# Start-up of the first two weight units: finer split of the first quarter's loads, hi/lo conversion and waits, plus warm-up matmuls on TensorE

A Trainium2 kernel in raw Bass, reviewed for correctness before it was run.

## The reference

~~~python
import math
import jax, jax.numpy as jnp
from jax import lax
import numpy as np
D_MODEL = 2048
BATCH = 1
SEQ = 512
DEPTH = 1
DEC_BATCH = 8
DEC_SEQ = 16
PAST_LEN = 128
CHUNK = 64
SSM_WIDTH = D_MODEL // 2
SSM_GROUP = 16
SSM_GROUPS = SSM_WIDTH // SSM_GROUP
SSM_STATE = 64
HEAD_DIM = 64
N_HEADS = (D_MODEL // 2) // HEAD_DIM
N_KV_HEADS = max(1, N_HEADS // 8)
GQA_GROUP = N_HEADS // N_KV_HEADS
ATTN_WIDTH = N_HEADS * HEAD_DIM
KV_WIDTH = N_KV_HEADS * HEAD_DIM
WINDOW = 128
BAND_CHUNKS = -(-WINDOW // CHUNK)
SCALE = HEAD_DIM ** -0.5
N_BUCKETS = 32
MAX_DISTANCE = 128
EPS = 1e-6
IN_WIDTH = 2 * SSM_WIDTH + 2 * ATTN_WIDTH + 2 * KV_WIDTH + 2 * D_MODEL
SPLITS = (SSM_WIDTH,
          2 * SSM_WIDTH,
          2 * SSM_WIDTH + ATTN_WIDTH,
          2 * SSM_WIDTH + ATTN_WIDTH + KV_WIDTH,
          2 * SSM_WIDTH + ATTN_WIDTH + 2 * KV_WIDTH,
          2 * SSM_WIDTH + 2 * ATTN_WIDTH + 2 * KV_WIDTH,
          2 * SSM_WIDTH + 2 * ATTN_WIDTH + 2 * KV_WIDTH + D_MODEL)
kernel_name = "hybrid_s5_swa_sink_stream_step"
def _rmsnorm(x, g):
    xf = x.astype(jnp.float32)
    y = xf * lax.rsqrt(jnp.mean(xf * xf, axis=-1, keepdims=True) + EPS) * g.astype(jnp.float32)
    return y.astype(x.dtype)
def _t5_bucket(rel):
    half = N_BUCKETS // 2
    n = -rel
    ret = jnp.where(n < 0, half, 0)
    n = jnp.abs(n)
    max_exact = half // 2
    nf = jnp.maximum(n, 1).astype(jnp.float32)
    large = max_exact + (jnp.log(nf / max_exact) / math.log(MAX_DISTANCE / max_exact)
                         * (half - max_exact)).astype(jnp.int32)
    large = jnp.minimum(large, half - 1)
    return ret + jnp.where(n < max_exact, n, large)
def _rel_bias(rel, table):
    b = table.astype(jnp.float32)[_t5_bucket(rel)]
    b = jnp.moveaxis(b, -1, 0)
    return b.reshape(N_KV_HEADS, GQA_GROUP, rel.shape[0], rel.shape[1])
def _sink_softmax(s, sinks):
    sk = sinks.astype(jnp.float32).reshape(N_KV_HEADS, GQA_GROUP, 1, 1)
    m = jnp.maximum(jnp.max(s, axis=-1, keepdims=True), sk)
    e = jnp.exp(s - m)
    return e / (jnp.sum(e, axis=-1, keepdims=True) + jnp.exp(sk - m))
def _mixer_inputs(x, norm_gain, w_in, q_gain, k_gain):
    B, L = x.shape[0], x.shape[1]
    h = _rmsnorm(x, norm_gain) @ w_in
    u, z_a, q, k, v, z_b, g_a, g_b = jnp.split(h, SPLITS, axis=-1)
    q = _rmsnorm(q.reshape(B, L, N_HEADS, HEAD_DIM), q_gain)
    k = _rmsnorm(k.reshape(B, L, N_KV_HEADS, HEAD_DIM), k_gain)
    v = v.reshape(B, L, N_KV_HEADS, HEAD_DIM)
    return u, z_a, q, k, v, z_b, g_a, g_b
def _discretize(a_re, a_im, log_dt, b_re, b_im):
    a_re = a_re.astype(jnp.float32)
    a_im = a_im.astype(jnp.float32)
    b_re = b_re.astype(jnp.float32)
    b_im = b_im.astype(jnp.float32)
    dt = jnp.exp(log_dt.astype(jnp.float32))[:, None]
    mag = jnp.exp(a_re * dt)
    ang = a_im * dt
    lam_re = mag * jnp.cos(ang)
    lam_im = mag * jnp.sin(ang)
    den = a_re * a_re + a_im * a_im
    cr = ((lam_re - 1.0) * a_re + lam_im * a_im) / den
    ci = (lam_im * a_re - (lam_re - 1.0) * a_im) / den
    bb_re = cr[..., None] * b_re - ci[..., None] * b_im
    bb_im = cr[..., None] * b_im + ci[..., None] * b_re
    return lam_re, lam_im, bb_re, bb_im
def _combine(e1, e2):
    a1r, a1i, b1r, b1i = e1
    a2r, a2i, b2r, b2i = e2
    return (a2r * a1r - a2i * a1i,
            a2r * a1i + a2i * a1r,
            a2r * b1r - a2i * b1i + b2r,
            a2r * b1i + a2i * b1r + b2i)
def _s5(u, h0_re, h0_im, lam_re, lam_im, bb_re, bb_im, c_re, c_im, d_skip):
    B, L = u.shape[0], u.shape[1]
    uf = u.astype(jnp.float32).reshape(B, L, SSM_GROUPS, SSM_GROUP)
    bu_re = jnp.einsum('blgc,gpc->blgp', uf, bb_re)
    bu_im = jnp.einsum('blgc,gpc->blgp', uf, bb_im)
    a_re = jnp.broadcast_to(lam_re, (1, L, SSM_GROUPS, SSM_STATE))
    a_im = jnp.broadcast_to(lam_im, (1, L, SSM_GROUPS, SSM_STATE))
    acum_re, acum_im, h_re, h_im = lax.associative_scan(_combine, (a_re, a_im, bu_re, bu_im), axis=1)
    if h0_re is not None:
        h0r = h0_re.astype(jnp.float32)[:, None]
        h0i = h0_im.astype(jnp.float32)[:, None]
        h_re, h_im = (h_re + acum_re * h0r - acum_im * h0i,
                      h_im + acum_re * h0i + acum_im * h0r)
    y = (jnp.einsum('blgp,gcp->blgc', h_re, c_re.astype(jnp.float32))
         - jnp.einsum('blgp,gcp->blgc', h_im, c_im.astype(jnp.float32)))
    y = y.reshape(B, L, SSM_WIDTH) + d_skip.astype(jnp.float32) * u.astype(jnp.float32)
    return y.astype(u.dtype), h_re[:, -1], h_im[:, -1]
def _band_attention(q, k, v, rel_table, sinks):
    B, L = q.shape[0], q.shape[1]
    nc = L // CHUNK
    span = (BAND_CHUNKS + 1) * CHUNK
    qb = q.reshape(B, nc, CHUNK, N_KV_HEADS, GQA_GROUP, HEAD_DIM)
    def band(t):
        tc = t.reshape(B, nc, CHUNK, N_KV_HEADS, HEAD_DIM)
        tp = jnp.concatenate([jnp.zeros((B, BAND_CHUNKS) + tc.shape[2:], t.dtype), tc], axis=1)
        return jnp.concatenate([tp[:, j:j + nc] for j in range(BAND_CHUNKS + 1)], axis=2)
    kb, vb = band(k), band(v)
    s = jnp.einsum('bnqhgd,bnshd->bnhgqs', qb, kb).astype(jnp.float32) * SCALE
    q_off = jnp.arange(CHUNK)
    s_off = jnp.arange(span)
    rel = s_off[None, :] - BAND_CHUNKS * CHUNK - q_off[:, None]
    s = s + _rel_bias(rel, rel_table)
    key_chunk = jnp.arange(nc)[:, None] - BAND_CHUNKS + s_off[None, :] // CHUNK
    s = jnp.where((key_chunk >= 0)[None, :, None, None, None, :], s, -jnp.inf)
    p = _sink_softmax(s, sinks)
    o = jnp.einsum('bnhgqs,bnshd->bnqhgd', p.astype(vb.dtype), vb)
    return o.reshape(B, L, ATTN_WIDTH)
def _cached_attention(q, k, v, cache_k, cache_v, rel_table, sinks):
    Bd, T = q.shape[0], q.shape[1]
    R = cache_k.shape[1]
    kk = jnp.concatenate([cache_k.astype(k.dtype), k], axis=1)
    vv = jnp.concatenate([cache_v.astype(v.dtype), v], axis=1)
    qg = q.reshape(Bd, T, N_KV_HEADS, GQA_GROUP, HEAD_DIM)
    s = jnp.einsum('bqhgd,bshd->bhgqs', qg, kk).astype(jnp.float32) * SCALE
    rel = jnp.arange(R + T)[None, :] - R - jnp.arange(T)[:, None]
    s = s + _rel_bias(rel, rel_table)
    p = _sink_softmax(s, sinks)
    o = jnp.einsum('bhgqs,bshd->bqhgd', p.astype(vv.dtype), vv)
    return o.reshape(Bd, T, ATTN_WIDTH)
def _merge(x, y_ssm, z_a, o_attn, z_b, g_a, g_b, w_glu, b_glu, w_out_a, w_out_b, w_o):
    g = jax.nn.gelu(y_ssm, approximate=False)
    br_a = g * jax.nn.sigmoid(g @ w_glu + b_glu) * jax.nn.silu(z_a)
    br_b = o_attn * jax.nn.silu(z_b)
    mixed = jax.nn.sigmoid(g_a) * (br_a @ w_out_a) + jax.nn.sigmoid(g_b) * (br_b @ w_out_b)
    return x + mixed @ w_o
def setup_inputs(seed: int = 0) -> dict:
    key = jax.random.key(seed)
    ks = jax.random.split(key, 26)
    f32 = jnp.float32
    n = lambda k, s: jax.random.normal(k, s, f32)
    rows = min(WINDOW, PAST_LEN)
    return {
        "x_prompt": n(ks[0], (BATCH, SEQ, D_MODEL)),
        "x_sample": n(ks[1], (DEC_BATCH, DEC_SEQ, D_MODEL)),
        "cache_k": n(ks[2], (DEPTH, DEC_BATCH, rows, N_KV_HEADS, HEAD_DIM)),
        "cache_v": n(ks[3], (DEPTH, DEC_BATCH, rows, N_KV_HEADS, HEAD_DIM)),
        "state_ssm_re": 0.5 * n(ks[4], (DEPTH, DEC_BATCH, SSM_GROUPS, SSM_STATE)),
        "state_ssm_im": 0.5 * n(ks[5], (DEPTH, DEC_BATCH, SSM_GROUPS, SSM_STATE)),
        "norm_gain": 1.0 + 0.01 * n(ks[6], (DEPTH, D_MODEL)),
        "w_in": n(ks[7], (DEPTH, D_MODEL, IN_WIDTH)) * D_MODEL ** -0.5,
        "ssm_a_re": -0.5 + 0.01 * n(ks[8], (DEPTH, SSM_GROUPS, SSM_STATE)),
        "ssm_a_im": math.pi * jnp.arange(SSM_STATE, dtype=f32) + 0.01 * n(ks[9], (DEPTH, SSM_GROUPS, SSM_STATE)),
        "ssm_log_dt": jax.random.uniform(ks[10], (DEPTH, SSM_GROUPS), f32, math.log(1e-3), math.log(1e-1)),
        "ssm_b_re": n(ks[11], (DEPTH, SSM_GROUPS, SSM_STATE, SSM_GROUP)) * (2 * SSM_GROUP) ** -0.5,
        "ssm_b_im": n(ks[12], (DEPTH, SSM_GROUPS, SSM_STATE, SSM_GROUP)) * (2 * SSM_GROUP) ** -0.5,
        "ssm_c_re": n(ks[13], (DEPTH, SSM_GROUPS, SSM_GROUP, SSM_STATE)) * SSM_STATE ** -0.5,
        "ssm_c_im": n(ks[14], (DEPTH, SSM_GROUPS, SSM_GROUP, SSM_STATE)) * SSM_STATE ** -0.5,
        "ssm_d": n(ks[15], (DEPTH, SSM_WIDTH)),
        "w_glu": n(ks[16], (DEPTH, SSM_WIDTH, SSM_WIDTH)) * SSM_WIDTH ** -0.5,
        "b_glu": 0.01 * n(ks[17], (DEPTH, SSM_WIDTH)),
        "q_gain": 1.0 + 0.01 * n(ks[18], (DEPTH, HEAD_DIM)),
        "k_gain": 1.0 + 0.01 * n(ks[19], (DEPTH, HEAD_DIM)),
        "attn_sinks": n(ks[20], (DEPTH, N_HEADS)),
        "rel_bias": 0.5 * n(ks[21], (N_BUCKETS, N_HEADS)),
        "w_out_a": n(ks[22], (DEPTH, SSM_WIDTH, D_MODEL)) * SSM_WIDTH ** -0.5,
        "w_out_b": n(ks[23], (DEPTH, ATTN_WIDTH, D_MODEL)) * ATTN_WIDTH ** -0.5,
        "w_o": n(ks[24], (DEPTH, D_MODEL, D_MODEL)) * D_MODEL ** -0.5,
    }
def reference(x_prompt, x_sample, cache_k, cache_v, state_ssm_re, state_ssm_im,
              norm_gain, w_in, ssm_a_re, ssm_a_im, ssm_log_dt, ssm_b_re, ssm_b_im,
              ssm_c_re, ssm_c_im, ssm_d, w_glu, b_glu, q_gain, k_gain, attn_sinks,
              rel_bias, w_out_a, w_out_b, w_o):
    y_p, y_s = x_prompt, x_sample
    p_re, p_im, p_k, p_v = [], [], [], []
    s_re, s_im, s_k, s_v = [], [], [], []
    for l in range(DEPTH):
        lam_re, lam_im, bb_re, bb_im = _discretize(ssm_a_re[l], ssm_a_im[l], ssm_log_dt[l],
                                                   ssm_b_re[l], ssm_b_im[l])
        u, z_a, q, k, v, z_b, g_a, g_b = _mixer_inputs(y_p, norm_gain[l], w_in[l], q_gain[l], k_gain[l])
        y_ssm, h_re, h_im = _s5(u, None, None, lam_re, lam_im, bb_re, bb_im,
                                ssm_c_re[l], ssm_c_im[l], ssm_d[l])
        o = _band_attention(q, k, v, rel_bias, attn_sinks[l])
        y_p = _merge(y_p, y_ssm, z_a, o, z_b, g_a, g_b, w_glu[l], b_glu[l], w_out_a[l], w_out_b[l], w_o[l])
        keep = min(WINDOW, k.shape[1])
        p_re.append(h_re)
        p_im.append(h_im)
        p_k.append(k[:, -keep:])
        p_v.append(v[:, -keep:])
        u, z_a, q, k, v, z_b, g_a, g_b = _mixer_inputs(y_s, norm_gain[l], w_in[l], q_gain[l], k_gain[l])
        y_ssm, h_re, h_im = _s5(u, state_ssm_re[l], state_ssm_im[l], lam_re, lam_im, bb_re, bb_im,
                                ssm_c_re[l], ssm_c_im[l], ssm_d[l])
        o = _cached_attention(q, k, v, cache_k[l], cache_v[l], rel_bias, attn_sinks[l])
        y_s = _merge(y_s, y_ssm, z_a, o, z_b, g_a, g_b, w_glu[l], b_glu[l], w_out_a[l], w_out_b[l], w_o[l])
        s_re.append(h_re)
        s_im.append(h_im)
        s_k.append(k)
        s_v.append(v)
    prompt_ssm_re = jnp.stack(p_re)
    prompt_ssm_im = jnp.stack(p_im)
    prompt_k = jnp.stack(p_k)
    prompt_v = jnp.stack(p_v)
    sample_ssm_re = jnp.stack(s_re)
    sample_ssm_im = jnp.stack(s_im)
    sample_k = jnp.stack(s_k)
    sample_v = jnp.stack(s_v)
    return (y_p, y_s, prompt_ssm_re, prompt_ssm_im, prompt_k, prompt_v,
            sample_ssm_re, sample_ssm_im, sample_k, sample_v)
_drawn_inputs = setup_inputs
def setup_inputs(seed=0):
    import zlib
    import numpy as np
    out = dict(_drawn_inputs(seed))
    spreads = {}
    factors = {'norm_gain': 5.43,
     'ssm_a_re': 16.326,
     'b_glu': 64.0,
     'q_gain': 8.0,
     'k_gain': 5.497,
     'attn_sinks': 64.0,
     'rel_bias': 3.012,
     'cache_k': 3.414,
     'cache_v': 8.0}
    for name, (base, spread) in spreads.items():
        noise = np.random.default_rng([zlib.crc32(name.encode()), seed]).standard_normal(out[name].shape)
        drawn = base * np.exp(spread * noise) if base else spread * noise
        out[name] = __import__('jax').numpy.asarray(drawn.astype(out[name].dtype))
    for name, factor in factors.items():
        out[name] = (out[name] * factor).astype(out[name].dtype)
    return out
~~~

## The kernel before

This version passed the check below.

Parts that the change does not touch are left out, as marked.

~~~python
from contextlib import ExitStack
import concourse.bass as bass
from concourse import mybir
F32 = mybir.dt.float32
F32R = mybir.dt.float32r
ALU = mybir.AluOpType
ACT = mybir.ActivationFunctionType
AX = mybir.AxisListType
ds = bass.ds
P = 128
D = 2048
KT = D // P
PROMPT, SB, ST = 512, 8, 16
TOK = PROMPT + SB * ST
HALF = TOK // 2
TT = TOK // P
WB = 512
W = 1024
HT = W // P
GROUPS, CH, NS = 64, 16, 64
PAIRS = GROUPS // 2
STEP = 8
NCH = TOK // STEP
PCH = PROMPT // STEP
BLK = 8
HD, QC, BAND, PAD = 64, 64, 192, 128
SKEYS = PAD + ST
KVW = PAD + TOK
SCALE = HD ** -0.5
EPS = 1e-6
RELW = 256
MASK = -1e30
N_UNITS = 102
U_K, U_V, U_Q, U_Z, U_G, U_GLU, U_OUT, U_WO = 8, 9, 10, 18, 34, 66, 70, 86
TWO_PI = 6.283185307179586
ROUND = 12582912.0
PI_IN = 3.1415925
SBUF0 = 16512
C_AT = (8, 11, 13, 16)
NTOK = 10
NGRP = 42
SQ_LAG = 8
SSM_BANK = (6, 7, 5, 6)
KV_BANK = (0, 1, 4, 2, 3)
BRB_AT = ((), (), (0, 1), (2, 3), (4, 5), (6, 7), (), ())
class Steps:
    def __init__(self, eng, sem):
        self.eng, self.sem, self.base, self.n = eng, sem, 0, 0
    def inc(self, ins):
        ins.then_inc(self.sem, 1)
        self.n += 1
    def wait(self):
        self.eng.wait_ge(self.sem, self.base + self.n)
    def loop(self, i, per):
        self.start = self.base + self.n
        self.base, self.n, self.per = self.start + i * per, 0, per
    def end(self, count):
        assert self.n == self.per, (self.n, self.per)
        self.base, self.n = self.start + self.per * count, 0
def build(nc, xT, gain, wts, cst, onehot, rel_tab, sinks, sinks_s, a_re, a_im, log_dt, b_re, b_im, c_re, c_im,
          dskip, states, bglu, qg, kg, ckT, cv,
          x_tok, y_tok, h_prompt, h_sample, k_out, v_out):
    ctx = ExitStack()
    def dram(name, shape):
        return nc.dram_tensor(name, shape, F32, kind="Internal").ap()
    u_scr = dram("u_scr", (HT, P, TOK))
    q_scr = dram("q_scr", (16, HD, TOK))
    k_scr = dram("k_scr", (2, HD, KVW))
    v_scr = dram("v_scr", (KVW, P))
    f_scr = dram("f_scr", (16, QC, RELW))
    b_scr = dram("b_scr", (P, PAIRS, 2, P))
    c_scr = dram("c_scr", (2, NS, GROUPS, P))
    m_scr = dram("m_scr", (GROUPS, CH, P))
    z_scr = dram("z_scr", (16, P, TOK))
    g_scr = dram("g_scr", (32, P, PROMPT))
    gs_scr = dram("gs_scr", (P, 8 * WB))
# ... lines 77 to 80 left out
    X, M, R, T, E, S = 0, 20480, 30720, 43008, 48128, 50688
# ... lines 82 to 96 left out
    o_in = [at(f"o_in{i}", (M + 7680, T + 2560)[i], [P, 4, TOK]) for i in range(2)]
    x_raw = at("x_raw", M, [P, KT, TOK])
    u_raw = [at(f"u_raw{i}", (E + 1280, S + 1152)[i], [P, TOK]) for i in range(2)]
    u_out = [at(f"u_out{i}", M + (6912, 9344)[i], [P, TOK]) for i in range(2)]
# ... lines 101 to 107 left out
    U = at("U", M, [P, GROUPS, NCH])
    Bst = [at(f"Bst{i}", M + 5120 + 2048 * i, [P, BLK, 2, P]) for i in range(2)]
    H = at("H", M + 5120, [P, PAIRS, 2, NCH])
# ... lines 111 to 127 left out
    Ust = at("Ust", M + 4480, [P, 8, NCH])
    raw = [at(f"raw{i}", R + 2048 * i, [P, D]) for i in range(2)]
    w_hi = [at(f"w_hi{i}", R + 4096 + 4096 * i, [P, D], F32R) for i in range(2)]
    w_lo = [at(f"w_lo{i}", R + 6144 + 4096 * i, [P, D], F32R) for i in range(2)]
    sq = [at(f"sq{i}", T + 640 * i, [P, TOK]) for i in range(2)]
# ... lines 133 to 141 left out
    V = at("V", T, [P, PAIRS, 2, NCH])
# ... lines 143 to 145 left out
    G = [at(f"G{i}", (T, M + 5120)[i], [P, 4, TOK]) for i in range(2)]
# ... lines 147 to 184 left out
    fsb = at("fsb", E + 2184, [16, RELW])
    ones = at("ones", E, [P, P])
    kvb = at("kvb", E + 1280, [P, TT, 2 * P])
    q_tok = [at(f"q_tok{i}", (E, T + 2560)[i], [P, TT, WB]) for i in range(2)]
# ... lines 189 to 191 left out
    with ctx:
        def sem(name):
            return ctx.enter_context(nc.semaphore(name))
        ps = ctx.enter_context(nc.psum_tensor("ps", [P, 8, 512], F32))
        x_loaded = [sem(f"x_loaded{k}") for k in range(KT)]
        gain_loaded, small_loaded = sem("gain_loaded"), sem("small_loaded")
        ssm_loaded = sem("ssm_loaded")
        w_loaded = [sem(f"w_loaded{p}") for p in range(2)]
        w_hi_done, w_split = sem("w_hi_done"), sem("w_split")
        part_loaded, part_hi, part_split = [sem(f"part_loaded{c}") for c in range(12)], sem("part_hi"), sem("part_split")
        part_used = sem("part_used")
        u_first = sem("u_first")
# ... lines 204 to 208 left out
        dve_step = sem("dve_step")
        prep = sem("prep")
        par_dve, par_act = sem("par_dve"), sem("par_act")
        mats_ready = sem("mats_ready")
# ... lines 213 to 253 left out
        def quarter(q):
            return slice(4 * P * q, 4 * P * (q + 1))
        def halves(t):
            return t.rearrange("p (h n) -> p h n", h=2)
        def tiles(*parts):
            return [t[:, k, :] for t in parts for k in range(t.shape[1])]
        x_tiles = tiles(x_hi), tiles(x_lo)
        g_tiles = tiles(g_hi), tiles(g_lo)
        bra_tiles = tiles(bra_hi), tiles(bra_lo)
        brb_tiles = tiles(brb_hi), tiles(*brb_lo)
        mix_tiles = tiles(mix03_hi) + tiles(mix_hi)[4:], tiles(mix_lo)
        G_t, o_t = tiles(*G), tiles(*o_in)
        def V_part(b):
            return V[:, 4 * b:4 * b + 4].rearrange("p j r n -> p (j r n)").rearrange("p (b n) -> p b n", b=2)
        def V_psum(b):
            return ps[:, 4 + 2 * (b % 2):6 + 2 * (b % 2), 0:4 * NCH]
        def load_y(dma, c):
            for s in range(STEP):
                r = 16 * (7 - s)
                dma(Mst[r:r + 16, :, 16 * s:P],
                    m_scr[ds(8 * c, 8), :, 0:P - 16 * s].rearrange("g c n -> c g n")).then_inc(y_loaded, 16)
                dma(Ust[r:r + 16], u_scr[ds(c, 1), :, NCH * s:NCH * s + NCH].rearrange(
                    "t (g c) k -> c (t g) k", g=8)).then_inc(y_loaded, 16)
            dma(Cst[:], c_scr.rearrange("r p g n -> (r p) g n")[:, ds(8 * c, 8)]).then_inc(y_loaded, 16)
        def stage_h(dma, c):
            for r in range(2):
                for g2 in range(2):
                    dma(Hst[64 * r:64 * r + 64, g2::2],
                        H[64 * g2:64 * g2 + 64, ds(4 * c, 4), r, :]).then_inc(h_staged, 16)
        block = ctx.enter_context(nc.Block())
        @block.sync
        def _(spe):
            def load(n, slot):
                spe.dma_start(raw[slot][:], wts[ds(n, 1)].rearrange("a p n -> (a p) n")).then_inc(w_loaded[slot], 16)
            for q in range(4):
                for p in range(2):
                    spe.dma_start(raw[p][:, quarter(q)], wts[p][:, quarter(q)]).then_inc(part_loaded[2 * q + p], 16)
                for k in range(4 * q, 4 * q + 4):
                    spe.dma_start(x_raw[:, k, :], xT[k]).then_inc(x_loaded[k], 16)
            for q in range(4):
                if q < 3:
                    spe.wait_ge(part_split, 2 * q + 1)
                else:
                    spe.wait_ge(w_split, 1)
                spe.dma_start(raw[0][:, quarter(q)], wts[2][:, quarter(q)]).then_inc(part_loaded[8 + q], 16)
            for t, src in ((tab, rel_tab), (hot, onehot)):
                spe.dma_start(t[:], src).then_inc(small_loaded, 16)
            spe.wait_ge(w_split, 2)
            load(3, 1)
            for t, src in ((sp["are"], a_re), (sp["aim"], a_im), (bre, b_re), (bim, b_im), (cre, c_re),
                           (cim, c_im), (dsk, dskip), (bcol, bglu), (qgc, qg), (kgc, kg),
                           (ident, cst[0]), (diag, cst[2][:, 0:CH])):
                spe.dma_start(t[:], src).then_inc(ssm_loaded, 16)
            for g2 in range(2):
                spe.dma_start(sp["dt"][64 * g2:64 * g2 + 64, :],
                              log_dt[g2:g2 + 1, :].broadcast_to([64, PAIRS])).then_inc(ssm_loaded, 16)
                spe.dma_start(sk[64 * g2:64 * g2 + 64, :], sinks[g2:g2 + 1, :].broadcast_to([64, 8])).then_inc(ssm_loaded, 16)
            for h in range(8):
                spe.dma_start(skS[16 * h:16 * h + 16, :], sinks_s[h:h + 1, :].broadcast_to([16, 2])).then_inc(ssm_loaded, 16)
            def next_unit(n, p):
                spe.wait_ge(w_split, n - 1)
                load(n, p)
            spe.wait_ge(prep, 2)
            for kv in range(2):
                spe.dma_start(k_scr[kv, :, 0:PAD], zeros[0:HD, :]).then_inc(pads_stored, 16)
            spe.dma_start(v_scr[0:PAD, :], zeros[:]).then_inc(pads_stored, 16)
            for p in range(2):
                next_unit(4 + p, p)
            spe.wait_ge(rel_copied, 1)
            spe.dma_start(f_scr, fsb[:].unsqueeze(1).broadcast_to([16, QC, RELW])).then_inc(f_stored, 16)
            def store_c(i):
                spe.wait_ge(mats_ready, i + 1)
                for r in range(2):
                    for g2 in range(2):
                        spe.dma_start(c_scr[r].rearrange("p (j a) n -> a p j n", a=2)[g2][:, ds(BLK * i, BLK)],
# ... lines 329 to 336 left out
            spe.wait_ge(blk_stored, 32 * 4)
            spe.wait_ge(c_stored, 64 * 4)
            for p in range(2):
                spe.wait_ge(u_stored[p], 64)
            for p in range(2):
                for s in range(4 * p, 4 * p + 4):
                    load_u(s)
                next_unit(18 + p, p)
            for b in range(2):
                spe.dma_start(Bst[b][:], b_scr[:, BLK * b:BLK * b + BLK]).then_inc(bst_loaded[b], 16)
            with spe.Fori(10, U_G // 2 + 1) as i:
                for p in range(2):
                    next_unit(2 * i + p, p)
            with spe.Fori(0, 7) as c:
                for k in range(4):
                    next_unit(U_G + 2 + 4 * c + k, k % 2)
                spe.wait_ge(y_done, c + 1)
                stage_h(spe.dma_start, c + 1)
                spe.wait_ge(gelu_stored, 128 * c + 128)
                load_y(spe.dma_start, c + 1)
            with spe.Fori(U_G // 2 + 15, N_UNITS // 2) as i:
                for p in range(2):
                    next_unit(2 * i + p, p)
        @block.gpsimd
        def _(pool):
            for k, (part, value) in enumerate(((ones[:], 1.0), (zeros[:], 0.0))):
                if k:
                    pool.wait_ge(prep, k)
                nc.gpsimd.memset(part, value).then_inc(prep, 1)
            def low(p, cols=slice(0, D)):
                return nc.gpsimd.tensor_tensor(w_lo[p][:, cols], raw[p][:, cols], w_hi[p][:, cols].bitcast(F32),
                                               ALU.subtract)
            pool.wait_ge(prep, 2)
            for q in range(4):
                for p in range(2):
                    if q < 3:
                        pool.wait_ge(part_hi, 2 * q + p + 1)
                    else:
                        pool.wait_ge(w_hi_done, p + 1)
                    low(p, quarter(q)).then_inc(part_split if q < 3 else w_split, 1)
            for q in range(4):
                if q < 3:
                    pool.wait_ge(part_hi, 6 + q + 1)
                else:
                    pool.wait_ge(w_hi_done, 3)
                low(0, quarter(q)).then_inc(part_split if q < 3 else w_split, 1)
            pool.wait_ge(w_hi_done, 4)
            low(1).then_inc(w_split, 1)
            with pool.Fori(2, N_UNITS // 2) as i:
                for p in range(2):
                    pool.wait_ge(w_hi_done, 2 * i + p + 1)
                    low(p).then_inc(w_split, 1)
        @block.tensor
        def _(pe):
            def k_tile(outs, p, k, k0, nk, act_tiles):
                c = (k0 + k) * P
                hi, lo = act_tiles
                for w, act in ((w_hi, hi), (w_hi, lo), (w_lo, hi)):
                    for h in range(2):
                        last = nc.tensor.matmul(outs[:, h, :], w[p][:, c:c + P],
                                                act[k][:, h * HALF:(h + 1) * HALF],
                                                start=(k == 0 and w is w_hi and act is hi),
                                                stop=(k == nk - 1 and w is w_lo))
                return last
            def product(outs, p, k0, nk, act_tiles, before=None):
                for k in range(nk):
                    if before is not None:
                        before(k)
                    last = k_tile(outs, p, k, k0, nk, act_tiles)
                return last
            def in_unit(n, p, before=None, whole=True, free=None):
                if whole:
                    pe.wait_ge(w_split, n + 1)
                if free is None:
                    free = n - 1
                pe.wait_ge(acc_free, free)
                product(acc(p), p, 0, KT, x_tiles, before).then_inc(proj_done, 1)
            def sum_squares(src, bank, weights):
                for h in range(2):
                    last = nc.tensor.matmul(ps[:, bank + h, 0:HALF], weights[:], src[:, h * HALF:(h + 1) * HALF],
                                            start=True, stop=True)
                return last
            def parts_of_unit2(k):
                if k in (0, 4, 8):
                    pe.wait_ge(part_split, 6 + k // 4 + 1)
                if k == 12:
                    pe.wait_ge(w_split, 3)
                if k == 8:
                    norm_sums()
            for k in range(KT):
                for p in range(2):
                    if k in (0, 4, 8):
                        pe.wait_ge(part_split, 2 * (k // 4) + p + 1)
                    if k == 12:
                        pe.wait_ge(w_split, p + 1)
                    pe.wait_ge(x_split, k + 1)
                    last = k_tile(acc(p), p, k, 0, KT, x_tiles)
                    if k == KT - 1:
                        last.then_inc(proj_done, 1)
                    elif k % 4 == 3 and p == 0:
                        last.then_inc(part_used, 1)
            def norm_sums():
                pe.wait_ge(small_loaded, SMALL * 16)
                nc.tensor.matmul(ps[0:16, 6, 0:RELW], tab[:], hot[:], start=True, stop=True).then_inc(rel_ready, 1)
                pe.wait_ge(ssum_done, 1)
                pe.wait_ge(prep, 2)
                sum_squares(ssum, 4, ones).then_inc(ss_ready, 1)
                for t in range(TT):
                    last = nc.tensor.matmul(ps[:, 7, t:t + 1], ssum[:, P * t:P * t + P], ones[:, 0:1],
                                            start=True, stop=True)
                last.then_inc(tok_ready, 1)
            def ssm_mats(i):
                pe.wait_ge(mats_ready, i + 1)
                for jj in range(2):
                    for ri in range(2):
                        for q in range(4):
                            j = 4 * jj + q
                            last = nc.tensor.matmul(ps[32 * q:32 * q + 32, 5, jj * P:(jj + 1) * P],
                                                    bdiag[:, j, ri, :], powers[:, j, 0, ri, 0:P],
                                                    start=(ri == 0), stop=(ri == 1))
                last.then_inc(kk_ready, 1)
                for part in range(4):
                    if part == 2:
                        pe.wait_ge(kk_copied, i + 1)
                    if part == 3:
                        pe.wait_ge(bt_copied, 4 * i + 1)
                    for j in range(2):
                        for ri in range(2):
                            last = nc.tensor.transpose(ps[:, SSM_BANK[part], (2 * j + ri) * P:(2 * j + ri + 1) * P],
                                                       powers[:, 2 * part + j, 1, ri, 0:P], ident[:])
                    last.then_inc(bt_ready, 1)
# ... lines 468 to 478 left out
            def tok_product(out, p, k, t, c, width):
                hi, lo = x_tiles[0][k][:, P * t:P * t + P], x_tiles[1][k][:, P * t:P * t + P]
                for act, w in ((hi, w_hi), (hi, w_lo), (lo, w_hi)):
                    last = nc.tensor.matmul(out, act, w[p][:, c:c + width],
                                            start=(k == 0 and act is hi and w is w_hi),
                                            stop=(k == KT - 1 and act is lo))
                return last
# ... lines 486 to 507 left out
            def turn_k():
                pe.wait_ge(bt_copied, 8)
                pe.wait_ge(k_normed, 1)
                for t in range(TT):
                    last = nc.tensor.transpose(ps[:, 5 + t // 4, (t % 4) * P:(t % 4 + 1) * P], kvb[:, t, 0:P], ident[:])
                last.then_inc(k_turned, 1)
            def turn_q(b, first):
                pe.wait_ge(q_normed, TT * b + TT)
                pe.wait_ge(q_copied, 4 * b + first)
                for t in range(TT):
                    for r in range(2):
                        out = ps[:, 5 + r, P * t:P * t + P] if t < 4 else ps[:, 7, P * r:P * r + P]
                        last = nc.tensor.transpose(out, q_tok[b][:, t, P * (first + r):P * (first + r) + P], ident[:])
                last.then_inc(q_turned, 1)
            def q_before(b, k):
# ... lines 523 to 566 left out
            for b in range(8):
# ... lines 568 to 573 left out
                for j in range(4):
                    for g2 in range(2):
                        for ri in range(2):
                            col = (2 * (j % 2) + ri) * NCH
                            last = nc.tensor.matmul(ps[64 * g2:64 * g2 + 64, 4 + 2 * (b % 2) + j // 2, col:col + NCH],
                                                    Bst[b // 2 % 2][:, 4 * (b % 2) + j, ri, 64 * g2:64 * g2 + 64],
                                                    U[:, 2 * (4 * b + j) + g2, :], start=True, stop=True)
                last.then_inc(v_ready, 1)
            z_unit(U_Z + 3, 1)
# ... lines 583 to 585 left out
            def y_unit(c):
                pe.wait_ge(y_loaded, 272 * c + 272)
                pe.wait_ge(h_staged, 64 * c + 64)
                for g in range(8):
                    for mat, src in ((Mst, Ust), (Cst, Hst)):
                        for m in range(0, P, HD):
                            out = ps[m:m + HD, 5 + g % 2, (g // 2) * NCH:(g // 2 + 1) * NCH]
                            last = nc.tensor.matmul(out, mat[:, g, m:m + HD], src[:, g, :],
                                                    start=mat is Mst, stop=mat is Cst)
                last.then_inc(y_done, 1)
            def scores(c, kv):
                pe.wait_ge(qk_loaded, 128 * c + 64 * kv + 64)
                for j in range(2):
                    for r in range(2):
                        rows = slice(HD * r, HD * r + HD)
                        last = nc.tensor.matmul(ps[:, 5 + r, j * BAND:(j + 1) * BAND],
                                                Qp[rows, 2 * j:2 * j + 2, :].rearrange("p a q -> p (a q)"), Kb[rows],
                                                start=True, stop=True)
                last.then_inc(scored, 1)
            def turn():
                for j in range(4):
                    nc.tensor.transpose(ps[:, 7, j * P:(j + 1) * P], Sb[:, j, 0:P], ident[:])
                    last = nc.tensor.transpose(ps[0:64, 5, j * P:(j + 1) * P], Sb[:, j, P:BAND], ident[:])
                last.then_inc(turned, 1)
            def weigh():
# ... lines 611 to 631 left out
            def sample_weigh():
                for kv in range(2):
                    for keys, pt in ((Vsm, PTsm), (Vst, PTst)):
                        for par in range(2):
                            last = nc.tensor.matmul(
                                ps[64 * par:64 * par + 64, 7, kv * 64:kv * 64 + 64].rearrange("p (j q) -> p j q", j=4),
                                keys[:, 64 * kv:64 * kv + 64],
# ... lines 639 to 666 left out
            def split_tile(bank, p, k, col, i, tiles, first, final):
                for act, w in ((tiles[0][k], w_hi), (tiles[1][k], w_hi), (tiles[0][k], w_lo)):
                    opens = first and act is tiles[0][k] and w is w_hi
                    if i < 4:
                        last = nc.tensor.matmul(ps[:, bank, :], w[p][:, col + P * i:col + P * i + P], act[:, 0:PROMPT],
                                                start=opens, stop=final and w is w_lo)
                    else:
                        last = nc.tensor.matmul(ps[:, bank, :], act[:, PROMPT:TOK], w[p][:, col:col + WB],
                                                start=opens, stop=final and w is w_lo)
                return last
            def g_group(c, first):
                y_unit(c)
                for k in range(KT):
# ... lines 680 to 682 left out
                    for i in range(TT):
                        if k == 0:
                            if first:
                                if i < 4:
                                    pe.wait_ge(acc_free, U_G - 2 - NTOK + i // 2 + 1)
                            elif i < 4:
                                pe.wait_ge(g_free, 4 * c + i - 3)
                            else:
# ... lines 691 to 698 left out
                sample_weigh()
            g_group(0, True)
            with pe.Fori(1, 8) as c:
                g_group(c, False)
            def glu_unit(n, p, first=False):
                pe.wait_ge(w_split, n + 1)
                if first:
                    pe.wait_ge(g_free, 30)
                elif n > U_GLU + 1:
                    pe.wait_ge(acc_free, n - 1 - NGRP)
                ready = (lambda k: pe.wait_ge(g_split, k + 1)) if first else None
# ... lines 710 to 712 left out
                product(acc4(p, 1), p, HT, HT, g_tiles).then_inc(proj_done, 1)
            glu_unit(U_GLU, 0, True)
            pe.wait_ge(o_copied, 25)
            pe.wait_ge(gs_free, 8)
# ... lines 717 to 719 left out
            def turn_sample(j, bank):
                pe.wait_ge(mixs_ready, j + 1)
                for f in range(4):
                    last = nc.tensor.transpose(ps[:, bank, P * f:P * f + P], gate_in[1][:, 4, P * f:P * f + P], ident[:])
                last.then_inc(mixs_turned, 1)
            def out_half(h):
# ... lines 726 to 753 left out
            def wo_tile(p, k, t):
                hi, lo = mix_tiles[0][k][:, P * t:P * t + P], mix_tiles[1][k][:, P * t:P * t + P]
                c = (k % 4) * WB
                for act, w in ((hi, w_hi), (hi, w_lo), (lo, w_hi)):
                    last = nc.tensor.matmul(ps[:, t, :], act, w[p][:, c:c + WB],
                                            start=(k == 0 and act is hi and w is w_hi),
                                            stop=(k == KT - 1 and act is lo))
                return last
# ... lines 762 to 778 left out
                            last.then_inc(y_tile, 1)
                last.then_inc(proj_done, 1)
            for b in range(4):
                for kg in range(4):
                    wo_unit(b, kg)
        @block.scalar
        def _(act):
            def A(out, in_, func, **kw):
                return nc.scalar.activation(out, in_, func, **kw)
            def load(out, src, s):
                act.dma_start(out, src).then_inc(s, 16)
            def hi(n, p, k):
                act.wait_ge(w_loaded[p], 16 * k + 16 * p - 16)
                act.wait_ge(proj_done, n - 1)
                A(w_hi[p][:], raw[p][:], ACT.Copy).then_inc(w_hi_done, 1)
            act.wait_ge(prep, 1)
            A(warm[:], ones[:, 0:1], ACT.Copy).then_inc(o_stored, 1)
            load(gcol[:], gain, gain_loaded)
            def hi_part2(q):
                act.wait_ge(part_loaded[8 + q], 16)
                if q < 3:
                    act.wait_ge(part_used, q + 1)
                else:
                    act.wait_ge(proj_done, 1)
                A(w_hi[0][:, quarter(q)], raw[0][:, quarter(q)], ACT.Copy).then_inc(part_hi if q < 3 else w_hi_done, 1)
            def square_x(k):
                if k == 0:
                    A(ssum[:], x_raw[:, 0, :], ACT.Square).then_inc(x_sq, 1)
                else:
                    if k > 2:
                        act.wait_ge(dve_step, k - 2)
                    A(sq[k % 2][:], x_raw[:, k, :], ACT.Square).then_inc(x_sq, 1)
            for k in range(KT):
                if k % 4 == 0:
                    q = k // 4
                    for p in range(2):
                        act.wait_ge(part_loaded[2 * q + p], 16)
                        A(w_hi[p][:, quarter(q)], raw[p][:, quarter(q)], ACT.Copy).then_inc(part_hi if q < 3 else w_hi_done, 1)
                if k >= KT - 2:
                    hi_part2(k - KT + 2)
                if k == 0:
                    act.wait_ge(gain_loaded, 16)
                act.wait_ge(x_loaded[k], 16)
                A(x_hi[:, k, :], x_raw[:, k, :], ACT.Copy, scale=gcol[:, k:k + 1]).then_inc(x_hi_done, 1)
                if k >= SQ_LAG:
                    square_x(k - SQ_LAG)
            hi_part2(2)
            for k in range(KT - SQ_LAG, KT - 4):
                square_x(k)
            for p in range(2):
                act.wait_ge(proj_done, p + 1)
                A(halves(u_raw[p][:]), acc(p), ACT.Copy).then_inc(acc_free, 1)
            hi_part2(3)
            for k in range(KT - 4, KT):
                square_x(k)
            def root(var, count):
                act.wait_ge(var_ready, count + 1)
                A(sq[0][:], var[:], ACT.Sqrt).then_inc(root_ready, 1)
            root(rinv, 0)
            act.wait_ge(tok_var, 1)
            A(rt[:], hvar[:, 0:TT], ACT.Sqrt).then_inc(tok_root, 1)
            act.wait_ge(w_loaded[1], 16)
            act.wait_ge(proj_done, 2)
            A(w_hi[1][:], raw[1][:], ACT.Copy).then_inc(w_hi_done, 1)
            act.wait_ge(rel_ready, 1)
            A(fsb[:], ps[0:16, 6, 0:RELW], ACT.Copy).then_inc(rel_copied, 1)
            def store_u(n, p, i, split=True):
                if split:
                    hi(n + 2, p, i + 1)
                act.wait_ge(acc_free, n + 1)
                act.dma_start(u_scr[ds(n, 1)].rearrange("a p n -> (a p) n"), Eb[p][:]).then_inc(u_stored[p], 16)
            def kk_evac(i):
                if i:
                    act.wait_ge(blk_stored, 32 * i)
                act.wait_ge(kk_ready, i + 1)
                A(kk[:], ps[:, 5, 0:2 * P].rearrange("p (j n) -> p j n", j=2), ACT.Copy).then_inc(kk_copied, 1)
            def bt_evac(i):
                for part in range(4):
                    act.wait_ge(bt_ready, 4 * i + part + 1)
                    dst = bT[:, 2 * part:2 * part + 2]
                    src = ps[:, SSM_BANK[part], :].rearrange("p (j r n) -> p j r n", j=2, r=2)
                    A(dst[:, :, 0], src[:, :, 0], ACT.Copy)
                    A(dst[:, :, 1], src[:, :, 1], ACT.Copy, scale=-1.0).then_inc(bt_copied, 1)
            def ssm_store(i):
                act.wait_ge(bt_copied, 4 * i + 4)
# ... lines 864 to 891 left out
            def tok_evac(blk, n, dst, src):
                for t in range(TT):
                    if t < TT - 1:
                        act.wait_ge(tok_tile, (TT - 1) * blk + t + 1)
                    else:
                        act.wait_ge(proj_done, n + 1)
                    A(dst[:, t, :], src(t), ACT.Copy, scale=rt[:, t:t + 1]).then_inc(tok_free, 1)
            act.wait_ge(pads_stored, 16 * 3)
            act.wait_ge(f_stored, 16)
# ... lines 901 to 912 left out
            act.wait_ge(k_turned, 1)
            A(k_norm[:], ps[:, 5:7, :].rearrange("p b n -> p (b n)")[:, 0:TOK], ACT.Copy,
              scale=kgc[:, 0:1]).then_inc(k_copied, 1)
            act.wait_ge(k_copied, 1)
# ... lines 917 to 931 left out
            def store_q(b, first):
                act.wait_ge(q_turned, 2 * b + first // 2 + 1)
                for r in range(2):
                    j = 4 * b + first + r
                    if j >= 2:
                        act.wait_ge(q_stored[r], 16 * (j // 2))
                    A(sq[r][:, 0:4 * P], ps[:, 5 + r, :], ACT.Copy, scale=qgc[:, 0:1])
                    A(sq[r][:, 4 * P:TOK], ps[:, 7, P * r:P * r + P], ACT.Copy, scale=qgc[:, 0:1]).then_inc(q_copied, 1)
                    act.wait_ge(q_copied, j + 1)
                    act.dma_start(q_scr[2 * j:2 * j + 2].rearrange("a d n -> (a d) n"), sq[r][:]).then_inc(q_stored[r], 16)
# ... lines 942 to 964 left out
            store_q(1, 2)
            def gate(func, scr, n, idx, p, i, split=True):
                if split:
                    hi(n + 2, p, i + 1)
# ... lines 969 to 971 left out
                act.dma_start(scr, Eb[p][:]).then_inc(z_stored[p], 16)
            def gate_z(i, p, split=True):
                gate(ACT.Silu, z_scr[ds(2 * i + p, 1)].rearrange("a p n -> (a p) n"), U_Z + 2 * i + p, 2 * i + p, p,
                     U_Z // 2 + i, split)
# ... lines 976 to 978 left out
            for b in range(8):
# ... lines 980 to 982 left out
                if b % 2 == 0:
                    A(V_part(b), V_psum(b), ACT.Copy).then_inc(v_evac[0], 1)
                if b in (1, 3):
                    load(Bst[b // 2][:], b_scr[:, BLK * (b // 2 + 2):BLK * (b // 2 + 3)], bst_loaded[b // 2])
# ... lines 987 to 989 left out
            def load_qk(c, kv):
                for r in range(2):
                    rows = slice(HD * r, HD * r + HD)
                    h = 8 * kv + 4 * r
                    load(Qp[rows], q_scr[h:h + 4, :, ds(QC * c, QC)].rearrange("h d n -> d h n"), qk_loaded)
# ... lines 995 to 1054 left out
            def g_body(c, first, last):
# ... lines 1056 to 1094 left out
                if last:
                    act.wait_ge(gel_loaded, 16 * HT)
                    act.wait_ge(proj_done, U_GLU - 2)
                    for t in range(HT):
                        A(g_hi[:, t, :], G_t[t], ACT.Copy).then_inc(g_hi_done, 1)
                hi_g(c, 4)
                exps(c, 2, 2, SKEYS)
# ... lines 1102 to 1119 left out
            for n in range(4):
# ... lines 1121 to 1131 left out
                for m in (2 * n, 2 * n + 1):
                    for t in BRB_AT[m]:
                        act.wait_ge(o_loaded[t // 4], 16)
                        A(brb_hi[:, t, :], o_t[t], ACT.Copy).then_inc(brb_hi_done, 1)
                    act.wait_ge(bra_done, m + 1)
                    A(bra_hi[:, m, :], Eb[m % 2][:], ACT.Copy).then_inc(bra_hi_done, 1)
            def load_gates(j, part):
                m = 4 * j + 16 * (1 - part)
                act.dma_start(gate_in[part][:, 0:4, :], g_scr[m:m + 4].rearrange("t p n -> p t n")).then_inc(gate_loaded[part], 16)
                act.dma_start(gate_in[part][:, 4, :], gs_scr[:, P * m:P * m + WB]).then_inc(gate_loaded[part], 16)
            def copy_sample(j, bank):
                act.wait_ge(mixs_turned, j + 1)
                A(mixed[:, 4 * j:4 * j + 4, PROMPT:TOK], ps[:, bank, :].rearrange("p (f n) -> p f n", f=4),
                  ACT.Copy).then_inc(mixs_done, 1)
            def hi_out(n):
                hi(n, n % 2, n // 2)
            def mix_hi_tile(t):
                act.wait_ge(mix_done, t + 1)
                act.wait_ge(mixs_done, t // 4 + 1)
                A(mix_tiles[0][t], mixed[:, t, :], ACT.Copy).then_inc(mix_hi_done, 1)
            act.wait_ge(bra_split, HT)
            for part in range(2):
# ... lines 1154 to 1198 left out
        def _(dve):
# ... lines 1200 to 1518 left out
            def softmax(c, k, nh, width, pin, bias_ap, neg_sink, sink, hidden=0):
# ... lines 1520 to 1539 left out
                v.tensor_tensor(s3, s3, rec[:, 0:nh].unsqueeze(2).to_broadcast([P, nh, width]),
                                ALU.mult).then_inc(probs, 1)
            def copy_pt(c, k, main, tail, banks, rows, cols):
                dve.wait_ge(turned, 3 * c + k + 1)
                st.inc(v.tensor_copy(main[:], ps[:, banks[0], 0:cols]))
                v.tensor_copy(tail[:], ps[0:rows, banks[1], 0:cols]).then_inc(pt_copied, 1)
            def gate_o(c, k, cols):
                dve.wait_ge(pv_done, 3 * c + k + 1)
                dve.wait_ge(o_stored, 48 * c + 16 * k + 1)
                dve.wait_ge(zb_loaded[k], 16 * c + 16)
                v.tensor_tensor(Ob[:, 0:cols], ps[:, 7, 0:cols], zbt[k][:], ALU.mult).then_inc(o_copied, 1)
            v.memset(rec[:], 0.0).then_inc(o_copied, 1)
            dve.wait_ge(bias_loaded, 16 * 10)
# ... lines 1553 to 1641 left out
SMALL = 2
SSM = 12 + 4 + 8
def kernel(**inputs):
# ... lines 1645 to 1648 left out
    a = {k: np.asarray(v) for k, v in inputs.items()}
    def cols(w, nk, nm):
        return w.reshape(nk, P, nm, P).transpose(2, 1, 0, 3)
    def units(w, nk, nm):
# ... lines 1653 to 1669 left out
    cst[2, :, 0:CH] = np.tile(np.eye(CH), (8, 1))
# ... lines 1671 to 1693 left out
    for name, t in data.items():
        arrays["in_" + name] = np.ascontiguousarray(t)
        args[name] = nc.dram_tensor("in_" + name, arrays["in_" + name].shape, F32, kind="ExternalInput").ap()
    for name, shape in outs.items():
        args[name] = nc.dram_tensor("out_" + name, shape, F32, kind="ExternalOutput").ap()
# ... lines 1699 to 1713 left out
~~~

## The change

The change shortens the time before the first projection matmul. Columns `0:P` of weight units 0 and 1 are loaded, rounded and split ahead of the rest of their first quarter, so k-tile 0 can start after a small transfer, and columns `P:4 * P` follow for k-tiles 1 to 3. While those first transfers run, TensorE multiplies `ones` by itself `WARM` times into an unused PSUM bank, so that its clock is already raised when real work arrives. The counts on `part_hi` and `part_split` move up by two for everything after the first quarter.

~~~diff
--- before.py
+++ after.py
@@ -39,8 +39,9 @@
 C_AT = (8, 11, 13, 16)
 NTOK = 10
 NGRP = 42
 SQ_LAG = 8
+WARM = 12
 SSM_BANK = (6, 7, 5, 6)
 KV_BANK = (0, 1, 4, 2, 3)
 BRB_AT = ((), (), (0, 1), (2, 3), (4, 5), (6, 7), (), ())
 class Steps:
@@ -284,16 +285,23 @@
         @block.sync
         def _(spe):
             def load(n, slot):
                 spe.dma_start(raw[slot][:], wts[ds(n, 1)].rearrange("a p n -> (a p) n")).then_inc(w_loaded[slot], 16)
-            for q in range(4):
+            for p in range(2):
+                spe.dma_start(raw[p][:, 0:P], wts[p][:, 0:P]).then_inc(part_loaded[p], 16)
+            spe.dma_start(x_raw[:, 0, :], xT[0]).then_inc(x_loaded[0], 16)
+            for p in range(2):
+                spe.dma_start(raw[p][:, P:4 * P], wts[p][:, P:4 * P]).then_inc(part_loaded[p], 16)
+            for k in range(1, 4):
+                spe.dma_start(x_raw[:, k, :], xT[k]).then_inc(x_loaded[k], 16)
+            for q in range(1, 4):
                 for p in range(2):
                     spe.dma_start(raw[p][:, quarter(q)], wts[p][:, quarter(q)]).then_inc(part_loaded[2 * q + p], 16)
                 for k in range(4 * q, 4 * q + 4):
                     spe.dma_start(x_raw[:, k, :], xT[k]).then_inc(x_loaded[k], 16)
             for q in range(4):
                 if q < 3:
-                    spe.wait_ge(part_split, 2 * q + 1)
+                    spe.wait_ge(part_split, 2 * q + 3)
                 else:
                     spe.wait_ge(w_split, 1)
                 spe.dma_start(raw[0][:, quarter(q)], wts[2][:, quarter(q)]).then_inc(part_loaded[8 + q], 16)
             for t, src in ((tab, rel_tab), (hot, onehot)):
@@ -366,18 +374,24 @@
             def low(p, cols=slice(0, D)):
                 return nc.gpsimd.tensor_tensor(w_lo[p][:, cols], raw[p][:, cols], w_hi[p][:, cols].bitcast(F32),
                                                ALU.subtract)
             pool.wait_ge(prep, 2)
-            for q in range(4):
+            for p in range(2):
+                pool.wait_ge(part_hi, p + 1)
+                low(p, slice(0, P)).then_inc(part_split, 1)
+            for p in range(2):
+                pool.wait_ge(part_hi, p + 3)
+                low(p, slice(P, 4 * P)).then_inc(part_split, 1)
+            for q in range(1, 4):
                 for p in range(2):
                     if q < 3:
-                        pool.wait_ge(part_hi, 2 * q + p + 1)
+                        pool.wait_ge(part_hi, 2 * q + p + 3)
                     else:
                         pool.wait_ge(w_hi_done, p + 1)
                     low(p, quarter(q)).then_inc(part_split if q < 3 else w_split, 1)
             for q in range(4):
                 if q < 3:
-                    pool.wait_ge(part_hi, 6 + q + 1)
+                    pool.wait_ge(part_hi, 8 + q + 1)
                 else:
                     pool.wait_ge(w_hi_done, 3)
                 low(0, quarter(q)).then_inc(part_split if q < 3 else w_split, 1)
             pool.wait_ge(w_hi_done, 4)
@@ -417,17 +431,22 @@
                                             start=True, stop=True)
                 return last
             def parts_of_unit2(k):
                 if k in (0, 4, 8):
-                    pe.wait_ge(part_split, 6 + k // 4 + 1)
+                    pe.wait_ge(part_split, 8 + k // 4 + 1)
                 if k == 12:
                     pe.wait_ge(w_split, 3)
                 if k == 8:
                     norm_sums()
+            pe.wait_ge(prep, 1)
+            for i in range(WARM):
+                nc.tensor.matmul(ps[:, 7, 0:P], ones[:], ones[:], start=True, stop=True)
             for k in range(KT):
                 for p in range(2):
-                    if k in (0, 4, 8):
-                        pe.wait_ge(part_split, 2 * (k // 4) + p + 1)
+                    if k < 2:
+                        pe.wait_ge(part_split, 2 * k + p + 1)
+                    if k in (4, 8):
+                        pe.wait_ge(part_split, 2 * (k // 4) + p + 3)
                     if k == 12:
                         pe.wait_ge(w_split, p + 1)
                     pe.wait_ge(x_split, k + 1)
                     last = k_tile(acc(p), p, k, 0, KT, x_tiles)
@@ -808,9 +827,14 @@
                     if k > 2:
                         act.wait_ge(dve_step, k - 2)
                     A(sq[k % 2][:], x_raw[:, k, :], ACT.Square).then_inc(x_sq, 1)
             for k in range(KT):
-                if k % 4 == 0:
+                if k < 2:
+                    for p in range(2):
+                        act.wait_ge(part_loaded[p], 16 * k + 16)
+                        cols = slice(P, 4 * P) if k else slice(0, P)
+                        A(w_hi[p][:, cols], raw[p][:, cols], ACT.Copy).then_inc(part_hi, 1)
+                elif k % 4 == 0:
                     q = k // 4
                     for p in range(2):
                         act.wait_ge(part_loaded[2 * q + p], 16)
                         A(w_hi[p][:, quarter(q)], raw[p][:, quarter(q)], ACT.Copy).then_inc(part_hi if q < 3 else w_hi_done, 1)
~~~

## The check

The check is the build for the chip, then a run in the instruction-level simulator with its race detector on. The run must end, and the outputs must be finite and agree with the reference within bounds. The ways it can end:

A. it passes
B. a data race: two accesses to the same memory (SBUF, PSUM or DRAM) that nothing orders, a PSUM bank conflict among them
C. a semaphore race: a wait that different increments can meet, or an increment or clear that is not ordered with a wait and can change what the wait sees
D. deadlock or hang: instructions wait on each other for ever, whether the build finds the cycle, the simulator stops, or the run times out
E. NaN or inf turns up in an output or on the way
F. wrong values: finite, but they differ from the reference by more than the check allows
G. a read of memory that was never written or still holds another tile's data, or an access out of bounds
H. the build refuses the kernel: no space, an operand or instruction that the hardware rules do not allow, or a check of the builder such as low-precision accumulation
I. the chip stops the program with an error

## The review, before the run

**`part_hi` (ACT to Pool).** ACT now increments 1, 2 (columns `0:P`), 3, 4 (`P:4P`), 5, 6 (q=1) and 7, 8 (q=2). `hi_part2(0..2)` then gives 9, 10, 11. Pool waits for `p + 1`, `p + 3`, `2 * q + p + 3` (5, 6, 7, 8) and `8 + q + 1` (9, 10, 11). All match. The last quarter still uses `w_hi_done` 1, 2, and unit 2 ends at 3.

**`part_split` (Pool to PE and SP).** Pool increments 1 to 8 for units 0 and 1, then 9 to 11 for unit 2.
- PE waits for 1, 2 at k=0, 3, 4 at k=1, 5, 6 at k=4 and 7, 8 at k=8. `parts_of_unit2` waits for 9, 10, 11. Tiles 2 and 3 are covered by the k=1 wait.
- SP reloads quarter q of `raw[0]` after `2 * q + 3`, which is 3, 5, 7. Each is the increment of the last `low(0, ...)` that reads that quarter, and Pool had already waited for ACT's read. This is safe.

**`w_hi` and `w_lo` reuse.** `part_used` still counts k=3, 7, 11, and `hi_part2` still waits for it. Nothing changes there.

**Warm-up matmuls.** They read `ones`, ordered by `pe.wait_ge(prep, 1)` after Pool's first memset. They write `ps[:, 7, 0:P]`, whose next shown use is PE's own `ps[:, 7, t:t + 1]` in `norm_sums`. That use opens with `start=True`, and its reader waits for `tok_ready`. In the shown code no other engine touches bank 7 this early. Later overwrites of `ones` by `q_tok[0]` come after PE's later `sum_squares` read, which the old version already had to order. The dtype is plain F32, as in `sum_squares`.

**Deadlock.** The first SP transfers are issued with no wait. For the first quarter of units 0 and 1 ACT needs `prep`, `part_loaded`, `gain_loaded` and `x_loaded`, none of which depends on PE, DVE or Pool's `low`; its later waits are unchanged. No cycle is added.

**Shapes and values.** `0:P` and `P:4 * P` together cover `quarter(0)` in the load, in the ACT copy and in `low`. The `elif k % 4 == 0` branch still handles k=4, 8, 12. The arithmetic is the same, and no part of `w_hi` or `w_lo` is left unwritten.

**`part_loaded[0]` and `part_loaded[1]`: the place that deserves the least trust.** Each used to receive exactly one transfer and one wait for 16. Each now receives two:

- `spe.dma_start(raw[p][:, 0:P], wts[p][:, 0:P]).then_inc(part_loaded[p], 16)`
- `spe.dma_start(raw[p][:, P:4 * P], wts[p][:, P:4 * P]).then_inc(part_loaded[p], 16)`

SP issues all four with only the x tile between them and no wait, so both transfers on one semaphore can be in flight together. ACT then executes `act.wait_ge(part_loaded[p], 16 * k + 16)`. At k=0 that asks for 16 out of an eventual 32.

The Trainium skill's page "DMA: Bandwidth & Descriptors" says up to 16 engines finish a transfer independently and that completion is not FIFO per issuing engine. It warns that two in-flight DMAs on one semaphore can meet a wait meant for the first. For example, 12 arrivals from the first transfer and 4 from the second already make 16. ACT would then read `raw[p][:, 0:P]` with parts still missing. Sharing the SP queue is no substitute for order. The k=1 wait for 32 is sound because it is the full total.

The rest of the shown kernel avoids this shape. `x_loaded` has one semaphore per tile and the other `part_loaded` entries take one DMA each. `small_loaded` is waited on only at its total. `w_loaded` gets its next DMA only after the earlier one was consumed, through `w_split`.

The simulated values may well be right, since the smaller transfer is issued first. A detector that checks which increments can meet a wait should still object. The report should name the semaphore wait before any data access.

Chances: A 13%, B 5%, C 77%, D 1%, E 0.5%, F 1%, G 1%, H 1%, I 0.5%.

Forecast: C

## The result

The version failed with a semaphore race.

~~~text
SemaphoreRace: Activation (I-6337) waits for semaphore $123 part_loaded0 >= 16, which can be met by SP (I-208) (incremented it to 16) and also by SP (I-211) (incremented it to 32): on hardware the wait may pass after either.
~~~

## The repair

A later version passed the same check. Against the failing version:

~~~diff
--- before.py
+++ after.py
@@ -284,19 +284,19 @@
         block = ctx.enter_context(nc.Block())
         @block.sync
         def _(spe):
             def load(n, slot):
                 spe.dma_start(raw[slot][:], wts[ds(n, 1)].rearrange("a p n -> (a p) n")).then_inc(w_loaded[slot], 16)
             for p in range(2):
                 spe.dma_start(raw[p][:, 0:P], wts[p][:, 0:P]).then_inc(part_loaded[p], 16)
             spe.dma_start(x_raw[:, 0, :], xT[0]).then_inc(x_loaded[0], 16)
             for p in range(2):
-                spe.dma_start(raw[p][:, P:4 * P], wts[p][:, P:4 * P]).then_inc(part_loaded[p], 16)
+                spe.dma_start(raw[p][:, P:4 * P], wts[p][:, P:4 * P]).then_inc(x_loaded[1], 16)
             for k in range(1, 4):
                 spe.dma_start(x_raw[:, k, :], xT[k]).then_inc(x_loaded[k], 16)
             for q in range(1, 4):
                 for p in range(2):
                     spe.dma_start(raw[p][:, quarter(q)], wts[p][:, quarter(q)]).then_inc(part_loaded[2 * q + p], 16)
                 for k in range(4 * q, 4 * q + 4):
                     spe.dma_start(x_raw[:, k, :], xT[k]).then_inc(x_loaded[k], 16)
             for q in range(4):
                 if q < 3:
@@ -822,33 +822,37 @@
                 A(w_hi[0][:, quarter(q)], raw[0][:, quarter(q)], ACT.Copy).then_inc(part_hi if q < 3 else w_hi_done, 1)
             def square_x(k):
                 if k == 0:
                     A(ssum[:], x_raw[:, 0, :], ACT.Square).then_inc(x_sq, 1)
                 else:
                     if k > 2:
                         act.wait_ge(dve_step, k - 2)
                     A(sq[k % 2][:], x_raw[:, k, :], ACT.Square).then_inc(x_sq, 1)
             for k in range(KT):
-                if k < 2:
+                if k == 0:
                     for p in range(2):
-                        act.wait_ge(part_loaded[p], 16 * k + 16)
-                        cols = slice(P, 4 * P) if k else slice(0, P)
-                        A(w_hi[p][:, cols], raw[p][:, cols], ACT.Copy).then_inc(part_hi, 1)
+                        act.wait_ge(part_loaded[p], 16)
+                        A(w_hi[p][:, 0:P], raw[p][:, 0:P], ACT.Copy).then_inc(part_hi, 1)
+                elif k == 1:
+                    act.wait_ge(x_loaded[1], 48)
+                    for p in range(2):
+                        A(w_hi[p][:, P:4 * P], raw[p][:, P:4 * P], ACT.Copy).then_inc(part_hi, 1)
                 elif k % 4 == 0:
                     q = k // 4
                     for p in range(2):
                         act.wait_ge(part_loaded[2 * q + p], 16)
                         A(w_hi[p][:, quarter(q)], raw[p][:, quarter(q)], ACT.Copy).then_inc(part_hi if q < 3 else w_hi_done, 1)
                 if k >= KT - 2:
                     hi_part2(k - KT + 2)
                 if k == 0:
                     act.wait_ge(gain_loaded, 16)
-                act.wait_ge(x_loaded[k], 16)
+                if k != 1:
+                    act.wait_ge(x_loaded[k], 16)
                 A(x_hi[:, k, :], x_raw[:, k, :], ACT.Copy, scale=gcol[:, k:k + 1]).then_inc(x_hi_done, 1)
                 if k >= SQ_LAG:
                     square_x(k - SQ_LAG)
             hi_part2(2)
             for k in range(KT - SQ_LAG, KT - 4):
                 square_x(k)
             for p in range(2):
                 act.wait_ge(proj_done, p + 1)
                 A(halves(u_raw[p][:]), acc(p), ACT.Copy).then_inc(acc_free, 1)
~~~

## Which parts matter

Each of these was run through the same check:

- only the part of the repair at lines 293 to 293 (from `spe.dma_start(raw[p][:, P:4 * P], wts[p][:, P:4 * P]).then_inc(part_lo`) of the failing version: deadlocked ("DeadlockException: Deadlock detected! / simulate(): machine quiescent with 37 timeline(s) still parked — deadlock: /   core 0 I-235: parked on SemWait { wait: SyncWait { sync_type: semaphore, id: 136, ant_name: Some("part_split"), wait_mode: sem_ge_imm, wait_value: Some(3), wait_reg: None }, receive_overhead_ns: 0 }")
- only the part of the repair at lines 831 to 835 (from `if k < 2:`) of the failing version: failed with a semaphore race, as before
- only the part of the repair at lines 845 to 845 (from `act.wait_ge(x_loaded[k], 16)`) of the failing version: failed with a semaphore race, as before
- the repair without its part at lines 293 to 293 (from `spe.dma_start(raw[p][:, P:4 * P], wts[p][:, P:4 * P]).then_inc(part_lo`) of the failing version: failed with a semaphore race, as before
- the repair without its part at lines 831 to 835 (from `if k < 2:`) of the failing version: deadlocked ("DeadlockException: Deadlock detected! / simulate(): machine quiescent with 37 timeline(s) still parked — deadlock: /   core 0 I-235: parked on SemWait { wait: SyncWait { sync_type: semaphore, id: 136, ant_name: Some("part_split"), wait_mode: sem_ge_imm, wait_value: Some(3), wait_reg: None }, receive_overhead_ns: 0 }")
- the repair without its part at lines 845 to 845 (from `act.wait_ge(x_loaded[k], 16)`) of the failing version: passed the check

## Why

**The fault.** In the failing version SP puts two transfers on each of `part_loaded[0]` and `part_loaded[1]`. The first is `spe.dma_start(raw[p][:, 0:P], wts[p][:, 0:P]).then_inc(part_loaded[p], 16)`. The second is `spe.dma_start(raw[p][:, P:4 * P], wts[p][:, P:4 * P]).then_inc(part_loaded[p], 16)`. SP has no wait before or between them, so both can be in flight together.

ACT meets this with `act.wait_ge(part_loaded[p], 16 * k + 16)`. At k=0 it asks for 16 out of a total of 32. Nothing holds back the second increment until ACT has passed that wait, so either transfer's increment may be the one that satisfies it.

**The message.** It names `part_loaded0 >= 16`, met by SP I-208 (to 16) and by I-211 (to 32). SP's opening code order is two `0:P` loads, the x tile, then the two `P:4 * P` loads. The p=0 loads are therefore the first and the fourth, and the gap from 208 to 211 fits. `part_loaded[1]` has the same form in the code, but the message reports `part_loaded0` alone.

**What the repair does.** Two parts work together:
- Line 293 moves the `P:4 * P` transfers to `x_loaded[1]`. Each of `part_loaded[0]` and `part_loaded[1]` now has one transfer, so 16 is its total.
- Lines 831 to 835 make ACT wait at k=1 for `x_loaded[1]` at 48. That is two weight transfers plus x tile 1, 3 × 16, again the full total.

The fault is cured and not only silenced, because every shown wait on these semaphores now asks for the sum of all increments on its semaphore. ACT's reads of `0:P` and of `P:4 * P` each follow complete data. The price is that the copy of `P:4 * P` also waits for x tile 1.

**What the partial runs show.**
- Lines 831 to 835 alone, line 845 alone, and the repair without line 293 all kept the semaphore race. In each, both transfers still sit on `part_loaded[p]`.
- Line 293 alone, and the repair without lines 831 to 835, deadlocked. In code order ACT reaches the k=1 wait for `part_loaded[0]` at 32, but only 16 will ever come. `part_hi` stays at 2, so Pool stops at `pool.wait_ge(part_hi, p + 3)`, which needs 3. `part_split` stays at 2, and the parked I-235 wants 3. Two shown waits ask for that value: SP's `2 * q + 3` at q=0 and PE's `2 * k + p + 1` at k=1, p=0. The message does not name the engine.
- The repair without line 845 passed. The old `act.wait_ge(x_loaded[k], 16)` at k=1 then comes after ACT has already seen 48, so it is only redundant.

So line 293 and lines 831 to 835 are both needed, and line 845 is tidying. The rewritten k=0 branch asks for the same 16 as before.

**What has nothing to do with it.** The warm-up matmuls, the renumbered `part_hi` and `part_split` waits, and the finer `low` calls on Pool all stand unchanged in the version that passed.

**Not settled.** When lines 831 to 835 are applied without line 293, `x_loaded[1]` receives only 16 against a wait for 48. By the arithmetic that would hang, but the runs report the race instead. A separate semaphore for the second pair of transfers, waited on at its total of 32, should serve as well; not run.

## On a chip

It can do harm on a chip: the Trainium skill's page "DMA: Bandwidth & Descriptors" says a DMA's 16 comes from engines that finish independently, and reports stale reads on trn2 when two in-flight DMAs shared one semaphore. Here some engines' arrivals from the `P:4 * P` transfer could make up the 16 while other engines still owe data for `raw[p][:, 0:P]`, so ACT would build `w_hi` for k-tile 0 from stale words. How often this kernel's timing would let that happen is not shown.

## The review in hindsight

The review forecast C and named the semaphore, the wait and both transfers that the tool reported. The step that decided it was to count increments per semaphore and then ask what holds the second one back: "SP issues all four with only the x tile between them and no wait, so both transfers on one semaphore can be in flight together." Setting that against a wait for "16 out of an eventual 32" settles it from the code.

The review also separated the sound wait from the unsound one. It said the k=1 wait for 32 "is sound because it is the full total", and the repair follows the same principle with 48 on `x_loaded[1]`. The `part_hi`, `part_split` and warm-up checks that it closed as safe stayed unchanged in the version that passed.

## What to carry to other kernels

When one DMA is cut into pieces, count the transfers on its completion semaphore again. If two can still be in flight at a wait, and it asks for less than their sum, it can pass before either has fully landed. Give each piece that is waited on separately its own semaphore, or wait for the full total before any piece is read. Move the increment and its wait together: in the runs above, moving only the increment turned the race into a deadlock.
